# A change to a kernel

A Trainium2 kernel in Tile for eight cores. Each change is traced through the code before it is run; then its result is given, and at the end why.

## The inputs

From the reference program:

~~~python
D_MODEL = 1024
BATCH = 1
SEQ = 1024
DEPTH = 2
CHUNK = 64
Q_BLOCK = 128
NORM_EPS = 1e-6
SB_HEADS = 8
SB_HEAD_DIM = 64
SB_WIDTH = SB_HEADS * SB_HEAD_DIM
POOL_WINDOWS = (2, 4, 8, 16)
POOL_GROUPS = len(POOL_WINDOWS)
POOL_WIDTH = D_MODEL - SB_WIDTH
POOL_GROUP_DIM = POOL_WIDTH // POOL_GROUPS
EVEN_IN_WIDTH = 3 * SB_WIDTH + POOL_WIDTH
EVEN_MIX_WIDTH = SB_WIDTH + POOL_WIDTH
GLA_HEADS = 4
GLA_KEY_WIDTH = D_MODEL // 2
GLA_VALUE_WIDTH = D_MODEL
GLA_KEY_DIM = GLA_KEY_WIDTH // GLA_HEADS
GLA_VALUE_DIM = GLA_VALUE_WIDTH // GLA_HEADS
GLA_GATE_RANK = 16
GLA_TAU = 16.0
ODD_IN_WIDTH = 2 * GLA_KEY_WIDTH + 2 * GLA_VALUE_WIDTH + GLA_GATE_RANK
FFN_HIDDEN = 2816
CONV_WIDTH = 3
N_EVEN = (DEPTH + 1) // 2
N_ODD = DEPTH // 2
kernel_name = "hybrid_stickbreak_pool_gla_convffn"
_drawn_inputs = setup_float32
def setup_float32(seed: int = 0) -> dict:
    key = jax.random.key(0)
    ks = jax.random.split(key, 20)
    f32 = jnp.float32
    def nrm(k, shape, scale):
        return jax.random.normal(k, shape, f32) * scale
    return {
        "x": nrm(ks[0], (BATCH, SEQ, D_MODEL), 1.0),
        "mix_norm_even": 1.0 + nrm(ks[1], (N_EVEN, D_MODEL), 0.02),
        "w_in_even": nrm(ks[2], (N_EVEN, D_MODEL, EVEN_IN_WIDTH), D_MODEL ** -0.5),
        "sb_q_gain": 1.0 + nrm(ks[3], (N_EVEN, SB_HEAD_DIM), 0.02),
        "sb_k_gain": 1.0 + nrm(ks[4], (N_EVEN, SB_HEAD_DIM), 0.02),
        "pool_w": nrm(ks[5], (N_EVEN, POOL_GROUPS, POOL_GROUP_DIM, POOL_GROUP_DIM), POOL_GROUP_DIM ** -0.5),
        "pool_scale": 1.0 + nrm(ks[6], (N_EVEN, POOL_WIDTH), 0.1),
        "w_out_even": nrm(ks[7], (N_EVEN, EVEN_MIX_WIDTH, D_MODEL), EVEN_MIX_WIDTH ** -0.5),
        "mix_norm_odd": 1.0 + nrm(ks[8], (N_ODD, D_MODEL), 0.02),
        "w_in_odd": nrm(ks[9], (N_ODD, D_MODEL, ODD_IN_WIDTH), D_MODEL ** -0.5),
        "gla_w_a2": nrm(ks[10], (N_ODD, GLA_GATE_RANK, GLA_KEY_WIDTH), GLA_GATE_RANK ** -0.5),
        "gla_b_a": nrm(ks[11], (N_ODD, GLA_KEY_WIDTH), 0.01),
        "gla_o_gain": 1.0 + nrm(ks[12], (N_ODD, GLA_VALUE_DIM), 0.02),
        "w_out_odd": nrm(ks[13], (N_ODD, GLA_VALUE_WIDTH, D_MODEL), GLA_VALUE_WIDTH ** -0.5),
        "ffn_norm": 1.0 + nrm(ks[14], (DEPTH, D_MODEL), 0.02),
        "ffn_w_up": nrm(ks[15], (DEPTH, D_MODEL, 2 * FFN_HIDDEN), D_MODEL ** -0.5),
        "ffn_conv_w": nrm(ks[16], (DEPTH, CONV_WIDTH, 2 * FFN_HIDDEN), CONV_WIDTH ** -0.5),
        "ffn_conv_b": nrm(ks[17], (DEPTH, 2 * FFN_HIDDEN), 0.01),
        "ffn_w_down": nrm(ks[18], (DEPTH, FFN_HIDDEN, D_MODEL), FFN_HIDDEN ** -0.5),
    }
def setup_float32(seed=0):
    import zlib
    import numpy as np
    out = dict(_drawn_inputs(seed))
    spreads = {}
    factors = {'mix_norm_even': 2.816,
     'sb_q_gain': 8.0,
     'sb_k_gain': 8.0,
     'mix_norm_odd': 3.473,
     'gla_b_a': 22.145,
     'gla_o_gain': 21.871,
     'ffn_norm': 2.878,
     'ffn_conv_b': 6.012}
    for name, (base, spread) in spreads.items():
        noise = np.random.default_rng([zlib.crc32(name.encode()), seed]).standard_normal(out[name].shape)
        drawn = base * np.exp(spread * noise) if base else spread * noise
        out[name] = __import__('jax').numpy.asarray(drawn.astype(out[name].dtype))
    for name, factor in factors.items():
        out[name] = (out[name] * factor).astype(out[name].dtype)
    return out
def setup_inputs():
    return {k: jnp.asarray(v).astype(jnp.bfloat16) for k, v in setup_float32(0).items()}
~~~

## The kernel

This version passes the check below. Parts that the changes do not touch are left out, as marked.

~~~python
import numpy as np
import ml_dtypes
import concourse.bass as bass
import concourse.tile as tile
from concourse import mybir
BF = mybir.dt.bfloat16
F32 = mybir.dt.float32
AF = mybir.ActivationFunctionType
OP = mybir.AluOpType
GROUPS = [list(range(8))]
D = 1024
# ... lines 12 to 18 stand in the diff
    p = np.arange(128)
    eye = np.eye(128)
    mask = np.where(p[None, :] >= p[:, None], -1.0e30, 0.0)
    blk = np.where((p[:, None] // 64) == (p[None, :] // 64), 1.0 / 64, 0.0)
    one_d = np.full((128, 128), 1.0 / 1024)
    one_v = np.full((128, 128), 1.0 / 256)
    same = (p[:, None] // 64) == (p[None, :] // 64)
    suf = np.where(same & (p[:, None] > p[None, :]), 1.0 / 16, 0.0)
    chk = np.zeros((128, 8))
    chk[:64, 0] = 1.0 / 16
    chk[64:, 1] = 1.0 / 16
    sel = np.zeros((128, 132))
    sel[p, p + 4] = 1.0
    halo = np.zeros((128, 132))
# ... lines 33 to 45 left out
        prev = (s[:, None] - 128) > (t[None, :] - w)
        out[c, :, 256:384] = prev / float(w)
        out[c, :, 384:388] = 0.0 if c == 0 else 1.0
        out[c, :, 388:396] = (np.arange(8) < c)[None, :]
    return out.astype(ml_dtypes.bfloat16)
def kernel(tc, ins, outs):
    nc = tc.nc
    out = outs[0]
    pid_p = nc.gpsimd.partition_id()
    ctab = nc.inline_tensor(_const_table(), name="ctab")
    ktab = nc.inline_tensor(_core_table(), name="ktab")
    with (
        tc.sbuf_pool(name="cst", bufs=1) as cst,
# ... lines 59 to 64 stand in the diff
        def zbank(nm="Z"):
            return pz.tile([128, 2, 512], F32, tag="Z", name=nm)
        def wtile(nm):
            return ring.tile([128, 4096], BF, tag="w", name=nm)
        rowa = cst.tile([16, 128], BF, name="rowa")
        nc.scalar.dma_start(out=rowa[0:8, :], in_=ins["mix_norm_even"][0, :].rearrange("(k p) -> k p", p=128))
        ct = cst.tile([128, 384], BF, name="ct")
        nc.scalar.dma_start(out=ct[:], in_=ctab[:, 0:384])
        ident = ct[:, 0:128]
        cmask = ct[:, 128:256]
        blk64 = ct[:, 256:384]
        nc.scalar.dma_start(out=rowa[8:9, 0:64], in_=ins["sb_q_gain"][:, :])
        nc.scalar.dma_start(out=rowa[8:9, 64:128], in_=ins["sb_k_gain"][:, :])
        mixT = cst.tile([128, 8, 132], BF, name="mixT")
        mixR = cst.tile([128, 8, 132], BF, name="mixR")
        wcomb = cst.tile([128, 8, D], BF, name="wcomb")
        kt = cst.tile([128, 400], BF, name="kt")
        xo = cst.tile([128, D], BF, name="xo")
        xh = cst.tile([4, D], BF, name="xh")
        hm = cst.tile([128, 12], F32, name="hm")
        rows = cst.tile([32, 128], BF, name="rows")
        ctb = cst.tile([128, 656], BF, name="ctb")
        ones_d = ctb[:, 0:128]
        ones_v = ctb[:, 128:256]
        sufm = ctb[:, 256:384]
        chk = ctb[:, 384:386]
        selm = ctb[:, 392:524]
        halom = ctb[:, 524:656]
# ... lines 93 to 105 stand in the diff
            wsl = ep.tile([128, 8, 320], BF, name="wsl")
            pw = ep.tile([128, 64], BF, name="pw")
            psb = ep.tile([128, 1], BF, name="psb")
            cr = [ep.tile([88, 2, 128], BF, name=f"cr{l}") for l in range(2)]
            xt = [ep.tile([128, 2, D], BF, name=f"xt{i}") for i in range(4)]
            xts = [xt[i // 2][:, i % 2, :] for i in range(8)]
            def x_load(i):
                nc.sync.dma_start(out=xt[i][:], in_=ins["x"][0, i * 256:(i + 1) * 256, :].rearrange("(b p) d -> p b d", p=128))
            x_load(0)
            x_load(1)
            nc.vector.memset(zt[:], 0.0)
            nc.vector.memset(eps[:], 1e-6)
            nc.vector.memset(mixT[:, 0, 0:4], 0.0)
            win = ins["w_in_even"][0, :, :].rearrange("(k p) c -> p k c", p=128)
# ... lines 120 to 122 left out
                nc.gpsimd.memset(xt[i][0:1, 0, 0:2], 0.0)
                x_load(i)
            nc.gpsimd.dma_start(out=wsl[:, :, 128:192], in_=win[:, :, bass.ds(pid_p * 64 + 1024, 64)])
            grp = pid_p // 2
            nc.gpsimd.dma_start(out=wsl[:, :, 192:320], in_=win[:, :, bass.ds(grp * 128 + 1536, 128)])
            nc.gpsimd.dma_start(out=kt[:], in_=ktab[bass.ds(pid_p, 1), :, :].rearrange("o p f -> p (o f)"))
            nc.gpsimd.memset(wcomb[0:1, 0, 0:2], 0.0)
            nc.gpsimd.memset(wcomb[64:65, 0, 0:2], 0.0)
            nc.sync.dma_start(out=ctb[:], in_=ctab[:, 384:1040])
            nc.sync.dma_start(out=rows[0:8, :], in_=ins["mix_norm_odd"][0, :].rearrange("(k p) -> k p", p=128))
            nc.sync.dma_start(out=rows[8:24, :], in_=ins["ffn_norm"][:, :].rearrange("l (k p) -> (l k) p", p=128))
            nc.sync.dma_start(out=rows[24:26, :], in_=ins["gla_o_gain"][0, :].rearrange("(k p) -> k p", p=128))
            for l in range(2):
# ... lines 136 to 141 stand in the diff
            nc.gpsimd.dma_start(out=pw[:], in_=ins["pool_w"][0, bass.ds(grp, 1), :, bass.ds(pid_p % 2 * 64, 64)].rearrange("g c e -> c (g e)"))
            nc.gpsimd.dma_start(out=psb[64:128, :], in_=ins["pool_scale"][0:1, bass.ds(pid_p * 64, 64)].rearrange("o c -> c o"))
            nc.gpsimd.dma_start(out=xo[:], in_=ins["x"][0, bass.ds(pid_p * 128, 128), :])
            nc.gpsimd.dma_start(out=xh[:], in_=ins["x"][0, bass.ds((pid_p + 7) % 8 * 128 + 124, 4), :])
            wu = bank(nm="warm")
            for _ in range(8):
                nc.tensor.matmul(wu[:], lhsT=zt[:, 0:128], rhs=zt[:], start=True, stop=True)
            nc.scalar.preload_act_table_set("natural_log_exp_and_others")
            def trans(i):
                junk = ep2.tile([128, D], BF, name="junk", tag="w", bufs=3)
                nc.scalar.activation(junk[:], xts[i], AF.Square, accum_out=ssq[:, i:i + 1])
                tp = bank(BF, [128, 8, 128], "tp")
                for k in range(8):
                    nc.tensor.transpose(tp[:, k, :], xts[i][:, k * 128:(k + 1) * 128], ident)
# ... lines 156 to 164 left out
            vps = bank(BF, [128, 1024], "vps")
            nc.tensor.transpose(vps[:, 0:9], rowa[0:9, :], ident[0:9, 0:9])
            nc.vector.tensor_copy(vea[:], vps[:, 0:9])
            g_b = g_even.unsqueeze(2)
            nc.vector.tensor_tensor(whi[:], wsl[:, :, 0:128], g_b.to_broadcast([128, 8, 128]), OP.mult)
            trans(2)
            trans(3)
            nc.vector.tensor_tensor(prod[:], wsl[:, :, 0:128], g_b.to_broadcast([128, 8, 128]), OP.mult)
            nc.vector.tensor_tensor(wlo[:], prod[:], whi[:], OP.subtract)
# ... lines 174 to 181 left out
            def stats(h):
                cs = slice(h * 4, h * 4 + 4)
                nc.vector.tensor_scalar(mx[:, cs], ssq[:, cs], 1.0 / 1024, 1e-6, OP.mult, OP.add)
                nc.vector.tensor_scalar(mxe[:, cs], mx[:, cs], 1e-6, None, OP.mult)
                nc.scalar.activation(rx[:, cs], mx[:, cs], AF.Ln)
                nc.scalar.activation(rx[:, cs], rx[:, cs], AF.Exp, scale=-0.5)
            def qk_mm(h):
                qk = bank(nm="qk")
# ... lines 190 to 193 left out
                nc.scalar.activation(sq[:], qk[:], AF.Square)
                return qk, sq
            def qk_norm(h, qk, sq):
                ms = bank(nm="ms")
                nc.tensor.matmul(ms[:], lhsT=blk64, rhs=sq[:], start=True, stop=False)
                for j in range(4):
                    i = h * 4 + j
                    nc.tensor.matmul(ms[:, j * 128:(j + 1) * 128], lhsT=mxe[:, i:i + 1].to_broadcast([128, 128]),
                                     rhs=ident, start=False, stop=(j == 3))
                rs = ep2.tile([128, 512], F32, name="rs")
                nc.scalar.activation(rs[:], ms[:], AF.Ln)
                nc.scalar.activation(rs[:], rs[:], AF.Exp, scale=-0.5)
                n = ep2.tile([128, 512], F32, name="n")
                nc.vector.scalar_tensor_tensor(n[:], qk[:], qk_gain, rs[:], OP.mult, OP.mult)
                nc.vector.tensor_copy(Qs[h][0:64, :], n[0:64, :])
                nc.scalar.activation(KK[h][0:64, :], n[64:128, :], AF.Copy)
                nc.vector.tensor_copy(KK[h][64:128, :], n[64:128, :])
                nc.vector.tensor_tensor(Qs[h][64:128, :], n[0:64, :], Qs[h][0:64, :], OP.subtract)
                nc.vector.tensor_tensor(Kl[h][:], n[64:128, :], KK[h][64:128, :], OP.subtract)
            def vx_mm(i):
                vp = bank(nm="vp")
                for k in range(8):
                    nc.tensor.matmul(vp[:, 0:192], lhsT=xT[i // 4][:, k, (i % 4) * 128:(i % 4) * 128 + 128], rhs=wvx[:, k, :],
                                     start=(k == 0), stop=(k == 7))
                nc.vector.tensor_scalar(vx[i][:], vp[:, 0:192], rx[:, i:i + 1], None, OP.mult)
            def att_z(i):
                n = (i + 1) * 128
                z = zbank("z")
                zf = z[:].rearrange("p a b -> p (a b)")
                q = Qs[i // 4]
                qs = slice((i % 4) * 128, (i % 4) * 128 + 128)
                for b0 in range(0, n, 512):
# ... lines 226 to 228 left out
                    nc.tensor.matmul(zf[:, b0:b1], lhsT=q[:, qs], rhs=KK[kb][:, 0:b1 - b0], start=True, stop=False)
                    nc.tensor.matmul(zf[:, b0:b1], lhsT=q[0:64, qs], rhs=Kl[kb][:, 0:b1 - b0], start=False, stop=not last)
                    if last:
                        nc.tensor.matmul(zf[:, n - 128:n], lhsT=ident, rhs=cmask, start=False, stop=True)
                f = ep2.tile([128, 1024], F32, name="f")
                fs[i] = f
                nc.scalar.activation(f[:, 0:n], zf[:, 0:n], AF.Sigmoid, scale=-0.125)
            def att_s(i):
                n = (i + 1) * 128
                f = fs[i]
                P = ep2.tile([128, 1025], F32, name="P")
                nc.vector.memset(P[:, n:n + 1], 1.0)
                nc.vector.tensor_tensor_scan(P[:, 0:n][:, ::-1], f[:, 0:n][:, ::-1], f[:, 0:n][:, ::-1], 1.0, OP.mult, OP.bypass)
                w = ep2.tile([128, 1024], BF, name="w", tag="w", bufs=3)
                nc.gpsimd.tensor_tensor(w[:, 0:n], P[:, 1:n + 1], P[:, 0:n], OP.subtract)
                ws[i] = w
            def att_t(i):
                w = ws[i]
                wp = bank(BF, [128, 8, 128], "wp")
                for j in range(i + 1):
                    nc.tensor.transpose(wp[:, j, :], w[:, j * 128:(j + 1) * 128], ident)
                wT = ep2.tile([128, 8, 128], BF, name="wT")
                nc.scalar.activation(wT[:, 0:i + 1, :], wp[:, 0:i + 1, :], AF.Copy)
                wTs[i] = wT
            def att_v(i):
                wT = wTs[i]
                op = bank(nm="op")
                for j in range(i + 1):
                    nc.tensor.matmul(op[0:64, 0:128], lhsT=vx[j][:, 0:64], rhs=wT[:, j, :], start=(j == 0), stop=(j == i))
                nc.vector.tensor_copy(mixT[0:64, i, 4:132], op[0:64, 0:128])
                if i < 7:
                    nc.vector.tensor_copy(mixT[0:64, i + 1, 0:4], op[0:64, 124:128])
            def pool_a(h):
                pl = bank(nm="pl")
# ... lines 263 to 269 left out
                nc.scalar.activation(pT[:], pl[:], AF.Copy)
                return pT
            def pool_b(h, pT):
                pq = bank(nm="pq")
                nc.tensor.matmul(pq[64:128, :], lhsT=pw[:], rhs=pT[:], start=True, stop=True)
                pqv = pq[64:128, :].rearrange("p (j t) -> p j t", j=4)
                nc.scalar.activation(mixT[64:128, h * 4:h * 4 + 4, 4:132], pqv, AF.Copy, scale=psc[64:128, :])
                m = 4 - h
                nc.scalar.activation(mixT[64:128, h * 4 + 1:h * 4 + 1 + m, 0:4], pqv[:, 0:m, 124:128], AF.Copy, scale=psc[64:128, :])
            def aux_vecs():
                vps = bank(BF, [128, 1024], "vps")
                nc.tensor.transpose(vps[:, 0:26], rows[0:26, :], ident[0:26, 0:26])
                nc.vector.tensor_copy(vec[:], vps[:, 0:26])
                for l in range(2):
                    cp = bank(BF, [128, 1024], "cp")
                    nc.tensor.transpose(cp[:, 0:88], cr[l][:, 0, :], ident[0:88, 0:88])
                    nc.tensor.transpose(cp[:, 88:176], cr[l][:, 1, :], ident[0:88, 0:88])
# ... lines 287 to 291 left out
            nc.vector.tensor_tensor(wvx[:], wsl[:, :, 128:320], g_b.to_broadcast([128, 8, 192]), OP.mult)
            stats(1)
            nc.vector.tensor_copy(psc[64:128, :], psb[64:128, :])
            nc.vector.tensor_copy(hm[:], kt[:, 384:396])
            nc.vector.tensor_scalar(xh[:], xh[:], hm[0:4, 0:1], None, OP.mult)
            qk_norm(0, qk0, sq0)
            qk1, sq1 = qk_mm(1)
            vx_mm(0)
            vx_mm(1)
            qk_norm(1, qk1, sq1)
            nc.scalar.preload_act_table_set("sigmoid_and_others")
            att_z(3)
            vx_mm(2)
            att_s(3)
            att_z(2)
# ... lines 307 to 315 stand in the diff
            vx_mm(7)
            pt0 = pool_a(0)
            att_s(6)
            att_v(3)
            att_t(2)
            att_z(5)
            pt1 = pool_a(1)
            att_v(2)
            att_s(5)
            order = [7, 6, 5, 4, 1, 0]
            for n in range(3, 9):
                if n < 6:
                    att_z(order[n])
                att_t(order[n - 3])
                if n < 6:
                    att_s(order[n])
                if n in (3, 4):
                    pool_b(n - 3, (pt0, pt1)[n - 3])
                if n >= 4:
                    att_v(order[n - 4])
                if n == 5:
# ... lines 337 to 347 stand in the diff
                    nc.tensor.matmul(ms[:, 0:n], lhsT=ones_d, rhs=sqs[:, m, :], start=(m == 0), stop=(m == 7))
                rs = lp.tile([128, n], F32, name=f"rs_{nm}", tag="rsn")
                nc.scalar.activation(rs[:], ms[:, 0:n], AF.Ln, bias=eps[:, 0:1])
                nc.scalar.activation(rs[:], rs[:], AF.Exp, scale=-0.5)
                h = lp.tile([128, 8, n], BF, name=f"h_{nm}", tag="hn")
                for m in range(8):
                    nc.vector.scalar_tensor_tensor(h[:, m, :], xres[:, m, :], gain[:, m:m + 1], rs[:], OP.mult, OP.mult)
                return h
            def up_load(l, c):
                wu = wtile(f"wu{l}_{c}")
                v = wu[:].rearrange("p (k s c) -> p k s c", k=8, s=2)
                src = ins["ffn_w_up"][l]
# ... lines 360 to 377 stand in the diff
                        uv = u[:, 0:2 * n].rearrange("p (s n) -> p s n", s=2)
                        for s in range(2):
                            for k in range(8):
                                nc.tensor.matmul(uv[:, s, :], lhsT=wu[:, k, s, tt * 128:(tt + 1) * 128], rhs=h[:, k, :], start=(k == 0), stop=(k == 7))
                        ys = []
                        for s in range(2):
                            ch = s * NT + t
                            y = lp2.tile([128, m], F32, name=f"y{s}")
                            nc.scalar.activation(y[:], uv[:, s, 2:n], AF.Identity, scale=cv[:, 88 + ch:89 + ch], bias=cv[:, 132 + ch:133 + ch])
# ... lines 387 to 401 stand in the diff
                xp = bank(nm="xp")
                ms = slice(m * 128, (m + 1) * 128)
                nc.tensor.matmul(xp[:, 0:132], lhsT=xo[:, ms], rhs=selm, start=True, stop=False)
                nc.tensor.matmul(xp[:, 0:132], lhsT=xh[0:4, ms], rhs=halom[0:4, :], start=False, stop=False)
                for r in range(8):
                    nc.tensor.matmul(xp[:, 0:132], lhsT=wcomb[:, r, ms], rhs=mixR[:, r, :], start=False, stop=(r == 7))
# ... lines 408 to 447 stand in the diff
            nc.scalar.activation(ga[:], gp[:], AF.Abs)
            nc.scalar.activation(ga[:], ga[:], AF.Exp, scale=-1.0)
# ... lines 450 to 582 stand in the diff
                    nc.tensor.matmul(xp[:, 0:130], lhsT=wos[c // 4][:, c % 4, m * 128:(m + 1) * 128], rhs=mg[:, c, :], start=(c == 0), stop=(c == 7))
# ... lines 584 to 608 stand in the diff
~~~

## The check

Each version is built for the chip and then run in the instruction-level simulator with its race detector on. The run must end, and the outputs must be finite and agree with the reference within bounds. A version can fail by a data race, a semaphore race, a deadlock, NaN or inf, wrong values, a read of memory that it has not written, or a refusal by the build. The simulator fills memory that was never written with NaN and refuses most reads of bytes that still belong to an earlier tile. Tile gives a tile its slot at its first write; tiles of one tag take their slots in the order in which the code first writes them, while other ready work may be reordered; a deadlock over slots is found when the kernel is built.

## Change 1, to the kernel above

~~~diff
--- before.py
+++ after.py
@@ -12,7 +12,7 @@
 HID = 2816
 NT = HID // 128
 E = mybir.EngineType
-ORDERED = {E.PE, E.Activation, E.DVE, E.Pool}
+ORDERED = {E.PE, E.Activation, E.DVE, E.Pool, E.SP}
 def input_shard_spec():
     return {}
 def _const_table():
@@ -59,6 +59,7 @@
         tc.sbuf_pool(name="ring", bufs=10) as ring,
         tc.psum_pool(name="ps", bufs=4) as ps,
         tc.psum_pool(name="pz", bufs=2) as pz,
+        tc.manual_schedule(engines=ORDERED),
     ):
         def bank(dt=F32, shape=None, nm="A"):
             return ps.tile(shape or [128, 512], dt, tag="A", name=nm)
@@ -93,13 +94,15 @@
         cvec = [cst.tile([128, 176], F32, name=f"cv{l}") for l in range(2)]
         vec = cst.tile([128, 26], F32, name="vec")
         g_odd, g_ffn, o_gain = vec[:, 0:8], [vec[:, 8:16], vec[:, 16:24]], vec[:, 24:26]
+        wo_in = ins["w_in_odd"][0]
+        wa = cst.tile([128, 8, 16], BF, name="wa")
+        wa2 = cst.tile([17, 512], BF, name="wa2")
         zt = cst.tile([128, 512], BF, name="zt")
         eps = cst.tile([128, 1], F32, name="eps")
         psc = cst.tile([128, 1], F32, name="psc")
         with (
             tc.sbuf_pool(name="early", bufs=1) as ep,
             tc.sbuf_pool(name="early2", bufs=2) as ep2,
-            tc.manual_schedule(engines=ORDERED),
         ):
             xT = [ep.tile([128, 8, 512], BF, name=f"xT{h}") for h in range(2)]
             ssq = ep.tile([128, 8], F32, name="ssq")
@@ -136,6 +139,9 @@
                 nc.sync.dma_start(out=cr[l][:, 0, :], in_=ins["ffn_conv_w"][l, 0:2, :].rearrange("j (t p) -> (j t) p", p=128))
                 nc.sync.dma_start(out=cr[l][0:44, 1, :], in_=ins["ffn_conv_w"][l, 2, :].rearrange("(t p) -> t p", p=128))
                 nc.sync.dma_start(out=cr[l][44:88, 1, :], in_=ins["ffn_conv_b"][l, :].rearrange("(t p) -> t p", p=128))
+            nc.sync.dma_start(out=wa[:], in_=wo_in[:, 3072:3088].rearrange("(k p) c -> p k c", p=128))
+            nc.sync.dma_start(out=wa2[0:16, :], in_=ins["gla_w_a2"][0])
+            nc.sync.dma_start(out=wa2[16:17, :], in_=ins["gla_b_a"][:, :])
             we = ins["w_out_even"]
             for s in range(2):
                 nc.sync.dma_start(out=wcomb[s * 64:(s + 1) * 64, :, :], in_=we[0, s * 512:(s + 1) * 512, :].rearrange("(r p) d -> p r d", p=64))
@@ -307,9 +313,9 @@
             vx_mm(3)
             att_s(2)
             att_z(7)
+            att_s(7)
             vx_mm(4)
             vx_mm(5)
-            att_s(7)
             att_t(3)
             att_z(6)
             vx_mm(6)
@@ -337,11 +343,13 @@
                     aux_vecs()
             nc.scalar.preload_act_table_set("natural_log_exp_and_others")
             att_v(0)
-        with tc.collective(replica_groups=GROUPS, shared_outs=[mixR[:]], sems=1) as cc:
-            (rs0,) = cc.sems
-            inc = cc.remote_dma_broadcast_einops(mixR[:], mixT[:], remote_sem=rs0, rearrange="R p S f -> S p R f")
-            cc.wait_inc(rs0, inc, acquire=[mixR[:]])
+        def alltoall(dst, src, pattern, **kw):
+            with tc.collective(replica_groups=GROUPS, shared_outs=[dst], sems=1) as cc:
+                inc = cc.remote_dma_broadcast_einops(dst, src, remote_sem=cc.sems[0], **{kw.get("kind", "rearrange"): pattern})
+                cc.wait_inc(cc.sems[0], inc, acquire=[dst])
+        alltoall(mixR[:], mixT[:], "R p S f -> S p R f")
         with tc.sbuf_pool(name="late", bufs=1) as lp, tc.sbuf_pool(name="late2", bufs=3) as lp2:
+            LNEXP, SILU = "natural_log_exp_and_others", "silu_and_others"
             def norm_h(xres, n, gain, sqs, nm):
                 ms = bank(nm="msn")
                 for m in range(8):
@@ -360,18 +368,17 @@
                 for s in range(2):
                     nc.sync.dma_start(out=v[:, :, s, :], in_=src[:, s * HID + c * 256:s * HID + (c + 1) * 256].rearrange("(k p) c -> p k c", p=128))
                 return v
-            def ffn(l, h, n, down):
+            def ffn(l, h, n, act_of, wd_load, down):
                 m = n - 2
                 cv = cvec[l]
-                wd = None
-                pend = []
+                late = []
+                def finish(t, ys):
+                    sa = lp2.tile([128, m], F32, name="sa")
+                    nc.scalar.activation(sa[:], ys[0][:], AF.Silu)
+                    nc.gpsimd.tensor_tensor(act_of(t), sa[:], ys[1][:], OP.mult)
                 for c in range(11):
                     wu = up_load(l, c)
-                    if c % 2 == 0:
-                        wd = wtile(f"wd{l}_{c}")
-                        r = min(4, NT - 2 * c)
-                        wdv = wd[:].rearrange("p (t d) -> p t d", t=4)
-                        nc.sync.dma_start(out=wdv[:, 0:r, :], in_=ins["ffn_w_down"][l, c * 256:c * 256 + r * 128, :].rearrange("(t p) d -> p t d", p=128))
+                    wd_load(c)
                     for tt in range(2):
                         t = 2 * c + tt
                         u = bank(nm="u")
@@ -387,15 +394,14 @@
                             nc.vector.scalar_tensor_tensor(y[:], uv[:, s, 1:n - 1], cv[:, 44 + ch:45 + ch], y[:], OP.mult, OP.add)
                             nc.vector.scalar_tensor_tensor(y[:], uv[:, s, 0:n - 2], cv[:, ch:ch + 1], y[:], OP.mult, OP.add)
                             ys.append(y)
-                        sa = lp2.tile([128, m], F32, name="sa")
-                        nc.scalar.activation(sa[:], ys[0][:], AF.Silu)
-                        act = lp2.tile([128, m], BF, name="act", tag="act", bufs=6)
-                        nc.gpsimd.tensor_tensor(act[:], sa[:], ys[1][:], OP.mult)
-                        pend.append((t, act, wdv[:, t % 4, :]))
-                        if len(pend) > 3:
-                            down(*pend.pop(0))
-                for a in pend:
-                    down(*a)
+                        late.append((t, ys))
+                        if t >= 1:
+                            finish(*late[t - 1])
+                        if t >= 3:
+                            down(t - 3)
+                finish(*late[NT - 1])
+                for t in range(NT - 3, NT):
+                    down(t)
             x1 = lp.tile([128, 8, 132], F32, name="x1", tag="x1")
             sq1 = lp.tile([128, 8, 132], BF, name="sq1", tag="sq")
             for m in range(8):
@@ -408,40 +414,68 @@
                 nc.vector.tensor_copy(x1[:, m, :], xp[:, 0:132])
                 nc.scalar.activation(sq1[:, m, :], xp[:, 0:132], AF.Square)
             h0 = norm_h(x1, 132, g_ffn[0], sq1, "f0")
+            nc.scalar.preload_act_table_set(SILU)
             ya = [zbank("ya"), zbank("yb")]
             for q in range(4):
                 nc.tensor.matmul(ya[q // 2][:, q % 2, 0:260], lhsT=zt[:, 0:128], rhs=zt[:, 0:260], start=True, stop=False)
             def yslice(m):
                 return ya[m // 4][:, (m // 2) % 2, (m % 2) * 130:(m % 2) * 130 + 130]
-            def down0(t, act, wd):
+            acts0, wds0 = {}, {}
+            def act0(t):
+                acts0[t] = lp2.tile([128, 130], BF, name="act", tag="act", bufs=6)
+                return acts0[t][:]
+            def wd_load0(c):
+                if c % 2 == 0:
+                    wd = wtile(f"wd0_{c}")
+                    r = min(4, NT - 2 * c)
+                    wds0[c // 2] = wd[:].rearrange("p (t d) -> p t d", t=4)
+                    nc.sync.dma_start(out=wds0[c // 2][:, 0:r, :], in_=ins["ffn_w_down"][0, c * 256:c * 256 + r * 128, :].rearrange("(t p) d -> p t d", p=128))
+            def down0(t):
                 for m in range(8):
-                    nc.tensor.matmul(yslice(m), lhsT=wd[:, m * 128:(m + 1) * 128], rhs=act[:], start=False, stop=(t == NT - 1 and m % 2 == 1))
-            ffn(0, h0, 132, down0)
+                    nc.tensor.matmul(yslice(m), lhsT=wds0[t // 4][:, t % 4, m * 128:(m + 1) * 128], rhs=acts0[t][:], start=False, stop=(t == NT - 1 and m % 2 == 1))
+            ffn(0, h0, 132, act0, wd_load0, down0)
+            nc.scalar.preload_act_table_set(LNEXP)
             x2 = lp.tile([128, 8, 130], F32, name="x2")
             sq2 = lp.tile([128, 8, 130], BF, name="sq2", tag="sq")
             for q in range(4):
-                nc.vector.tensor_tensor(x2[:, 2 * q:2 * q + 2, :], ya[q // 2][:, q % 2, 0:260].rearrange("p (a b) -> p a b", a=2),
-                                        x1[:, 2 * q:2 * q + 2, 2:132], OP.add)
-                nc.vector.tensor_scalar(x2[:, 2 * q:2 * q + 2, 0:2], x2[:, 2 * q:2 * q + 2, 0:2], hm[:, 0:1], None, OP.mult)
-                nc.scalar.activation(sq2[:, 2 * q:2 * q + 2, :], x2[:, 2 * q:2 * q + 2, :], AF.Square)
+                qs = slice(2 * q, 2 * q + 2)
+                nc.vector.tensor_tensor(x2[:, qs, :], ya[q // 2][:, q % 2, 0:260].rearrange("p (a b) -> p a b", a=2), x1[:, qs, 2:132], OP.add)
+                nc.vector.tensor_scalar(x2[:, qs, 0:2], x2[:, qs, 0:2], hm[:, 0:1], None, OP.mult)
+                nc.scalar.activation(sq2[:, qs, :], x2[:, qs, :], AF.Square)
             h1 = norm_h(x2, 130, g_odd, sq2, "m1")
-            wo_in = ins["w_in_odd"][0]
             def in_load(c0, nm):
                 wt = wtile(nm)
                 v = wt[:].rearrange("p (k c) -> p k c", k=8)
                 nc.sync.dma_start(out=v, in_=wo_in[:, c0:c0 + 512].rearrange("(k p) c -> p k c", p=128))
                 return v
-            wa = lp.tile([128, 8, 16], BF, name="wa")
-            nc.scalar.dma_start(out=wa[:], in_=wo_in[:, 3072:3088].rearrange("(k p) c -> p k c", p=128))
-            wa2 = lp.tile([17, 512], BF, name="wa2")
-            nc.scalar.dma_start(out=wa2[0:16, :], in_=ins["gla_w_a2"][0])
-            nc.scalar.dma_start(out=wa2[16:17, :], in_=ins["gla_b_a"][:, :])
+            def proj_tok(w, nm):
+                p = bank(nm=nm)
+                for k in range(8):
+                    nc.tensor.matmul(p[:], lhsT=h1[:, k, 2:130], rhs=w[:, k, :], start=(k == 0), stop=(k == 7))
+                return p
+            def proj_ch(w, t, nm):
+                p = bank(nm=nm)
+                for k in range(8):
+                    nc.tensor.matmul(p[:, 0:130], lhsT=w[:, k, t * 128:(t + 1) * 128], rhs=h1[:, k, :], start=(k == 0), stop=(k == 7))
+                return p
+            wk = in_load(512, "wk")
+            wv0 = in_load(1024, "wv0")
+            wv1 = in_load(1536, "wv1")
+            wq = in_load(0, "wq")
+            wr = [in_load(2048 + j * 512, f"wr{j}") for j in range(2)]
+            wos = []
+            for j in range(2):
+                wt = wtile(f"wo{j}")
+                v = wt[:].rearrange("p (t d) -> p t d", t=4)
+                nc.sync.dma_start(out=v, in_=ins["w_out_odd"][0, j * 512:(j + 1) * 512, :].rearrange("(t p) d -> p t d", p=128))
+                wos.append(v)
             aT = lp.tile([17, 128], BF, name="aT")
             nc.gpsimd.memset(aT[:], 1.0)
             ap_ = bank(nm="ap")
             for k in range(8):
                 nc.tensor.matmul(ap_[0:16, 0:128], lhsT=wa[:, k, :], rhs=h1[:, k, 2:130], start=(k == 0), stop=(k == 7))
             nc.vector.tensor_copy(aT[0:16, :], ap_[0:16, 0:128])
+            kp = proj_tok(wk, "kp")
             gp = bank(nm="gp")
             nc.tensor.matmul(gp[:], lhsT=aT[:], rhs=wa2[:], start=True, stop=True)
             ga = lp.tile([128, 512], F32, name="ga")
@@ -450,133 +484,102 @@
             nc.scalar.activation(ga[:], ga[:], AF.Ln, bias=1.0)
             la = lp.tile([128, 512], BF, name="la")
             nc.vector.scalar_tensor_tensor(la[:], gp[:], 0.0, ga[:], OP.min, OP.subtract)
+            vv = lp.tile([128, 1024], BF, name="vv")
+            vp0 = proj_tok(wv0, "vp")
+            nc.scalar.activation(vv[:, 0:512], vp0[:], AF.Copy)
+            dp = bank(nm="dp")
+            nc.tensor.matmul(dp[:], lhsT=sufm, rhs=la[:], start=True, stop=True)
+            ed = lp.tile([128, 512], F32, name="ed")
+            nc.scalar.activation(ed[:], dp[:], AF.Exp)
+            kd = lp.tile([128, 512], BF, name="kd")
+            nc.vector.tensor_tensor(kd[:], kp[:], ed[:], OP.mult)
             tp2 = bank(nm="tp2")
             for hd in range(4):
                 nc.tensor.matmul(tp2[:, hd * 2:hd * 2 + 2], lhsT=la[:, hd * 128:(hd + 1) * 128], rhs=chk, start=True, stop=True)
             dec = lp.tile([128, 4, 2], F32, name="dec")
             nc.scalar.activation(dec[:], tp2[:, 0:8].rearrange("p (h c) -> p h c", c=2), AF.Exp)
+            vp1 = proj_tok(wv1, "vp")
+            nc.scalar.activation(vv[:, 512:1024], vp1[:], AF.Copy)
             Pl = lp.tile([128, 4], F32, name="Pl")
             nc.vector.tensor_tensor(Pl[:], dec[:, :, 0], dec[:, :, 1], OP.mult)
-            Pr = lp.tile([128, 8, 4], F32, name="Pr")
-            with tc.collective(replica_groups=GROUPS, shared_outs=[Pr[:]], sems=1) as cc:
-                (rp,) = cc.sems
-                inc = cc.remote_dma_broadcast_einops(Pr[:], Pl[:], remote_sem=rp, repeat="R p f -> S p R f")
-                cc.wait_inc(rp, inc, acquire=[Pr[:]])
-            wk = in_load(512, "wk")
-            wv0 = in_load(1024, "wv0")
-            wv1 = in_load(1536, "wv1")
-            dp = bank(nm="dp")
-            nc.tensor.matmul(dp[:], lhsT=sufm, rhs=la[:], start=True, stop=True)
-            ed = lp.tile([128, 512], F32, name="ed")
-            nc.scalar.activation(ed[:], dp[:], AF.Exp)
-            kp = bank(nm="kp")
-            for k in range(8):
-                nc.tensor.matmul(kp[:], lhsT=h1[:, k, 2:130], rhs=wk[:, k, :], start=(k == 0), stop=(k == 7))
-            kd = lp.tile([128, 512], BF, name="kd")
-            nc.vector.tensor_tensor(kd[:], kp[:], ed[:], OP.mult)
-            vv = lp.tile([128, 1024], BF, name="vv")
-            for j, wv in enumerate((wv0, wv1)):
-                vp = bank(nm="vp")
-                for k in range(8):
-                    nc.tensor.matmul(vp[:], lhsT=h1[:, k, 2:130], rhs=wv[:, k, :], start=(k == 0), stop=(k == 7))
-                nc.scalar.activation(vv[:, j * 512:(j + 1) * 512], vp[:], AF.Copy)
+            Lo = lp.tile([128, 8, 130], BF, name="Lo")
+            Pb = Pl[:].unsqueeze(2).to_broadcast([128, 4, 2])
+            Phi = Lo[:, :, 128].rearrange("p (h s) -> p h s", s=2)
+            nc.vector.tensor_copy(Phi, Pb)
+            nc.vector.tensor_tensor(Lo[:, :, 129].rearrange("p (h s) -> p h s", s=2), Pb, Phi, OP.subtract)
             kv = [zbank("kv0"), zbank("kv1")]
-            for ch in range(2):
-                for hd in range(4):
-                    nc.tensor.matmul(kv[ch][:, hd // 2, (hd % 2) * 256:(hd % 2) * 256 + 256],
-                                     lhsT=kd[ch * 64:(ch + 1) * 64, hd * 128:(hd + 1) * 128],
-                                     rhs=vv[ch * 64:(ch + 1) * 64, hd * 256:(hd + 1) * 256], start=True, stop=True)
-            kv0 = lp.tile([128, 4, 256], F32, name="kv0s")
-            kv0p = kv[0][:].rearrange("p a (b c) -> p (a b) c", c=256)
-            kv1p = kv[1][:].rearrange("p a (b c) -> p (a b) c", c=256)
-            nc.scalar.activation(kv0[:], kv0p, AF.Copy)
-            Ll = lp.tile([128, 4, 256], BF, name="Ll")
+            kvv = [z[:].rearrange("p a (b c) -> p (a b) c", c=256) for z in kv]
+            kv0 = lp.tile([128, 4, 256], BF, name="kv0s")
+            for hp in range(2):
+                for ch in range(2):
+                    for hd in (2 * hp, 2 * hp + 1):
+                        nc.tensor.matmul(kvv[ch][:, hd, :], lhsT=kd[ch * 64:(ch + 1) * 64, hd * 128:(hd + 1) * 128],
+                                         rhs=vv[ch * 64:(ch + 1) * 64, hd * 256:(hd + 1) * 256], start=True, stop=True)
+                nc.scalar.activation(kv0[:, 2 * hp:2 * hp + 2, :], kvv[0][:, 2 * hp:2 * hp + 2, :], AF.Copy)
+                for hd in (2 * hp, 2 * hp + 1):
+                    nc.vector.scalar_tensor_tensor(Lo[:, 2 * hd:2 * hd + 2, 0:128], kv0[:, hd, :].rearrange("p (a c) -> p a c", a=2), dec[:, hd, 1:2],
+                                                   kvv[1][:, hd, :].rearrange("p (a c) -> p a c", a=2), OP.mult, OP.add)
+            nc.scalar.preload_act_table_set(SILU)
+            Li = lp.tile([128, 8, 130], BF, name="Li")
+            alltoall(Li[:], Lo[:], "R p S f -> S p R f")
+            qT = lp.tile([128, 4, 130], BF, name="qT")
+            qd = lp.tile([128, 4, 130], BF, name="qd")
+            nc.vector.memset(qT[:, :, 0:2], 0.0)
             for hd in range(4):
-                nc.vector.scalar_tensor_tensor(Ll[:, hd, :], kv0[:, hd, :], dec[:, hd, 1:2], kv1p[:, hd, :], OP.mult, OP.add)
-            Lr = lp.tile([128, 8, 1024], BF, name="Lr", tag="big")
-            with tc.collective(replica_groups=GROUPS, shared_outs=[Lr[:]], sems=1) as cc:
-                (rl,) = cc.sems
-                inc = cc.remote_dma_broadcast_einops(Lr[:], Ll[:].rearrange("p h c -> p (h c)"), remote_sem=rl, repeat="R p f -> S p R f")
-                cc.wait_inc(rl, inc, acquire=[Lr[:]])
-            rmask = hm[:, 4:12]
-            Pe = lp.tile([128, 8, 4], F32, name="Pe")
-            nc.vector.tensor_scalar(Pe[:], Pr[:], -1.0, None, OP.add)
-            nc.vector.tensor_tensor(Pe[:], Pe[:], rmask.unsqueeze(2).to_broadcast([128, 8, 4]), OP.mult)
-            nc.vector.tensor_scalar(Pe[:], Pe[:], 1.0, None, OP.add)
-            W = lp.tile([128, 8, 4], F32, name="W")
-            nc.vector.memset(W[:, 7, :], 1.0)
-            for r in range(6, -1, -1):
-                nc.vector.tensor_tensor(W[:, r, :], W[:, r + 1, :], Pe[:, r + 1, :], OP.mult)
-            nc.vector.tensor_tensor(W[:], W[:], rmask.unsqueeze(2).to_broadcast([128, 8, 4]), OP.mult)
-            dg = lp.tile([128, 7, 4, 128], BF, name="dg")
+                qp = proj_ch(wq, hd, "qp")
+                sc = 128.0 ** -0.5
+                nc.vector.tensor_scalar(qT[:, hd, 2:130], qp[:, 2:130], sc, None, OP.mult)
+                nc.vector.tensor_scalar(qd[:, hd, 0:2], qp[:, 0:2], sc, None, OP.mult)
+                nc.vector.tensor_scalar(qd[:, hd, 2:66], qp[:, 2:66], dec[:, hd, 0:1], sc, OP.mult, OP.mult)
+                nc.vector.tensor_scalar(qd[:, hd, 66:130], qp[:, 66:130], Pl[:, hd:hd + 1], sc, OP.mult, OP.mult)
+            Sx = lp.tile([128, 8, 128], F32, name="Sx")
+            So = lp.tile([128, 8, 128], BF, name="So")
+            nc.vector.memset(Sx[:, 0, :], 0.0)
+            nc.vector.memset(So[:, 0, :], 0.0)
+            Pr = lp.tile([128, 8], F32, name="Pr")
+            nc.vector.tensor_tensor(Pr[:], Li[:, :, 128], Li[:, :, 129], OP.add)
             for r in range(7):
-                for hd in range(4):
-                    nc.vector.tensor_scalar(dg[:, r, hd, :], ident, W[:, r, hd:hd + 1], None, OP.mult)
-            wq = in_load(0, "wq")
-            qT = lp.tile([128, 4, 130], BF, name="qT")
-            for hd in range(4):
-                qp = bank(nm="qp")
-                for k in range(8):
-                    nc.tensor.matmul(qp[:, 0:130], lhsT=wq[:, k, hd * 128:(hd + 1) * 128], rhs=h1[:, k, :], start=(k == 0), stop=(k == 7))
-                nc.scalar.activation(qT[:, hd, :], qp[:, 0:130], AF.Copy, scale=128.0 ** -0.5)
-            sr = lp.tile([128, 8, 130], F32, name="sr")
-            for j in range(2):
-                wr = in_load(2048 + j * 512, f"wr{j}")
-                for t in range(4):
-                    rp_ = bank(nm="rp")
-                    for k in range(8):
-                        nc.tensor.matmul(rp_[:, 0:130], lhsT=wr[:, k, t * 128:(t + 1) * 128], rhs=h1[:, k, :], start=(k == 0), stop=(k == 7))
-                    c = j * 4 + t
-                    nc.scalar.activation(sr[:, c, :], rp_[:, 0:130], AF.Silu)
-                    nc.gpsimd.tensor_scalar(sr[:, c, :], sr[:, c, :], o_gain[:, c % 2:c % 2 + 1], None, OP.mult)
-            si = zbank("si")
-            for hd in range(4):
-                for r in range(7):
-                    nc.tensor.matmul(si[:, hd // 2, (hd % 2) * 256:(hd % 2) * 256 + 256], lhsT=dg[:, r, hd, :],
-                                     rhs=Lr[:, r, hd * 256:(hd + 1) * 256], start=(r == 0), stop=(r == 6))
-            siv = si[:].rearrange("p a (b c) -> p (a b) c", c=256)
-            St = lp.tile([128, 3, 4, 256], BF, name="St")
-            oT = zbank("oT")
-            oT2 = bank(nm="oT2")
-            oT3 = bank(nm="oT3")
+                nc.vector.scalar_tensor_tensor(Sx[:, r + 1, :], Sx[:, r, :], Pr[:, r:r + 1], Li[:, r, 0:128], OP.mult, OP.add)
+            nc.vector.tensor_copy(So[:, 1:8, :], Sx[:, 1:8, :])
+            Si = lp.tile([128, 8, 128], BF, name="Si")
+            alltoall(Si[:], So[:], "R p S f -> S p R f")
+            oz = [zbank("oA"), zbank("oB")]
             def oslice(c):
                 b = c // 2
-                base = (oT[:, 0], oT[:, 1], oT2[:], oT3[:])[b]
-                return base[:, (c % 2) * 130:(c % 2) * 130 + 130]
+                return oz[b // 2][:, b % 2, (c % 2) * 130:(c % 2) * 130 + 130]
+            sr = lp.tile([128, 8, 130], F32, name="sr")
+            for c in range(8):
+                rp_ = proj_ch(wr[c // 4], c % 4, "rp")
+                nc.scalar.activation(sr[:, c, :], rp_[:, 0:130], AF.Silu)
+            for c in range(8):
+                hd, vs = c // 2, slice((c % 2) * 128, (c % 2) * 128 + 128)
+                nc.tensor.matmul(oslice(c)[:, 0:66], lhsT=kv0[:, hd, vs], rhs=qT[:, hd, 0:66], start=(c % 2 == 0), stop=False)
+                nc.tensor.matmul(oslice(c)[:, 66:130], lhsT=Lo[:, c, 0:128], rhs=qT[:, hd, 66:130], start=False, stop=False)
+            for c in range(8):
+                nc.vector.tensor_scalar(sr[:, c, :], sr[:, c, :], o_gain[:, c % 2:c % 2 + 1], None, OP.mult)
+            nc.scalar.preload_act_table_set(LNEXP)
             sqo = lp.tile([128, 8, 130], BF, name="sqo")
-            mo = [bank(nm="mo0"), bank(nm="mo1")]
             ro = lp.tile([128, 4, 130], F32, name="ro")
             mg = lp.tile([128, 8, 130], BF, name="mg")
             tg = lp.tile([128, 8, 130], F32, name="tg")
-            for hd in range(4):
-                nc.scalar.activation(St[:, 0, hd, :], siv[:, hd, :], AF.Copy)
-                nc.vector.scalar_tensor_tensor(St[:, 1, hd, :], siv[:, hd, :], dec[:, hd, 0:1], kv0[:, hd, :], OP.mult, OP.add)
-                nc.vector.scalar_tensor_tensor(St[:, 2, hd, :], siv[:, hd, :], Pl[:, hd:hd + 1], Ll[:, hd, :], OP.mult, OP.add)
-                for vh in range(2):
-                    c = hd * 2 + vh
-                    o = oslice(c)
-                    for j, (a, b) in enumerate(((0, 2), (2, 66), (66, 130))):
-                        nc.tensor.matmul(o[:, a:b], lhsT=St[:, j, hd, vh * 128:(vh + 1) * 128], rhs=qT[:, hd, a:b], start=True, stop=True)
-                    nc.scalar.activation(sqo[:, c, :], o, AF.Square)
-                mv = mo[hd // 2][:, (hd % 2) * 130:(hd % 2) * 130 + 130]
-                for vh in range(2):
-                    nc.tensor.matmul(mv, lhsT=ones_v, rhs=sqo[:, hd * 2 + vh, :], start=(vh == 0), stop=(vh == 1))
-                nc.scalar.activation(ro[:, hd, :], mv, AF.Ln, bias=eps[:, 0:1])
-                nc.scalar.activation(ro[:, hd, :], ro[:, hd, :], AF.Exp, scale=-0.5)
-                nc.vector.tensor_tensor(tg[:, 2 * hd:2 * hd + 2, :], sr[:, 2 * hd:2 * hd + 2, :], ro[:, hd:hd + 1, :].to_broadcast([128, 2, 130]), OP.mult)
-                for vh in range(2):
-                    c = hd * 2 + vh
-                    nc.vector.tensor_tensor(mg[:, c, :], oslice(c), tg[:, c, :], OP.mult)
-            wos = []
-            for j in range(2):
-                wt = wtile(f"wo{j}")
-                v = wt[:].rearrange("p (t d) -> p t d", t=4)
-                nc.sync.dma_start(out=v, in_=ins["w_out_odd"][0, j * 512:(j + 1) * 512, :].rearrange("(t p) d -> p t d", p=128))
-                wos.append(v)
+            for c in range(8):
+                nc.tensor.matmul(oslice(c), lhsT=Si[:, c, :], rhs=qd[:, c // 2, :], start=False, stop=(c % 2 == 1))
+            for b in range(4):
+                nc.scalar.activation(sqo[:, 2 * b:2 * b + 2, :], oz[b // 2][:, b % 2, 0:260].rearrange("p (a c) -> p a c", a=2), AF.Square)
+            for p in range(2):
+                mv = bank(nm="mo")
+                for b in range(2):
+                    for vh in range(2):
+                        nc.tensor.matmul(mv[:, b * 130:b * 130 + 130], lhsT=ones_v, rhs=sqo[:, p * 4 + b * 2 + vh, :], start=(b == 0 and vh == 0), stop=(b == 1 and vh == 1))
+                rv = ro[:, 2 * p:2 * p + 2, :]
+                nc.scalar.activation(rv, mv[:, 0:260].rearrange("p (a c) -> p a c", a=2), AF.Ln, bias=eps[:, 0:1])
+                nc.scalar.activation(rv, rv, AF.Exp, scale=-0.5)
+                for b in (2 * p, 2 * p + 1):
+                    cs = slice(2 * b, 2 * b + 2)
+                    nc.vector.tensor_tensor(tg[:, cs, :], sr[:, cs, :], ro[:, b:b + 1, :].to_broadcast([128, 2, 130]), OP.mult)
+                    nc.vector.tensor_tensor(mg[:, cs, :], oz[b // 2][:, b % 2, 0:260].rearrange("p (a c) -> p a c", a=2), tg[:, cs, :], OP.mult)
             x3 = lp.tile([128, 8, 130], F32, name="x3", tag="x1")
             sq3 = lp.tile([128, 8, 130], BF, name="sq3", tag="sq")
-            x3h = lp.tile([128, 8, 130], BF, name="x3h", tag="mg2")
-            x3l = lp.tile([128, 8, 130], BF, name="x3l")
             for m in range(8):
                 xp = bank(nm="xp")
                 for c in range(8):
@@ -584,25 +587,40 @@
                 nc.vector.tensor_tensor(x3[:, m, :], xp[:, 0:130], x2[:, m, :], OP.add)
                 nc.scalar.activation(sq3[:, m, :], x3[:, m, :], AF.Square)
             h2 = norm_h(x3, 130, g_ffn[1], sq3, "f1")
+            nc.scalar.preload_act_table_set(SILU)
+            x3h = lp.tile([128, 8, 130], BF, name="x3h")
+            x3l = lp.tile([128, 8, 130], BF, name="x3l")
             nc.gpsimd.tensor_copy(x3h[:], x3[:])
             nc.gpsimd.tensor_tensor(x3l[:], x3[:], x3h[:], OP.subtract)
             yo = zbank("yo")
-            for m in range(8):
-                reg = yo[:, m // 4, (m % 4) * 128:(m % 4) * 128 + 128]
-                nc.tensor.matmul(reg, lhsT=x3h[:, m, 2:130], rhs=ident, start=(m % 4 == 0), stop=False)
-                nc.tensor.matmul(reg, lhsT=x3l[:, m, 2:130], rhs=ident, start=False, stop=False)
-            def down1(t, act, wd):
-                for hf in range(2):
-                    nc.tensor.matmul(yo[:, hf, :], lhsT=act[:], rhs=wd[:, hf * 512:(hf + 1) * 512], start=False, stop=(t == NT - 1))
-            ffn(1, h2, 130, down1)
-            fin = lp.tile([128, D], BF, name="fin")
+            acts1 = lp.tile([128, NT, 128], BF, name="acts1")
+            wds1 = {}
+            def wd_chunk(hf, j):
+                wd = wtile(f"wd1_{hf}_{j}")
+                r = min(8, NT - 8 * j)
+                wds1[hf, j] = wd[:].rearrange("p (t d) -> p t d", t=8)
+                nc.sync.dma_start(out=wds1[hf, j][:, 0:r, :], in_=ins["ffn_w_down"][1, j * 1024:j * 1024 + r * 128, hf * 512:(hf + 1) * 512].rearrange("(t p) d -> p t d", p=128))
+            def wd_load1(c):
+                if c % 4 == 0:
+                    wd_chunk(0, c // 4)
+            def start1(hf):
+                for m in range(4):
+                    reg = yo[:, hf, m * 128:(m + 1) * 128]
+                    nc.tensor.matmul(reg, lhsT=x3h[:, hf * 4 + m, 2:130], rhs=ident, start=(m == 0), stop=False)
+                    nc.tensor.matmul(reg, lhsT=x3l[:, hf * 4 + m, 2:130], rhs=ident, start=False, stop=False)
+            def down1(t, hf=0):
+                if t == 0:
+                    start1(hf)
+                nc.tensor.matmul(yo[:, hf, :], lhsT=acts1[:, t, :], rhs=wds1[hf, t // 8][:, t % 8, :], start=False, stop=(t == NT - 1))
+            ffn(1, h2, 130, lambda t: acts1[:, t, :], wd_load1, down1)
+            for j in range(3):
+                wd_chunk(1, j)
+            fin = [lp.tile([128, 512], BF, name=f"fin{i}") for i in range(2)]
+            allt = [lp.tile([128, 8, 512], BF, name=f"allt{i}") for i in range(2)]
             for hf in range(2):
-                (nc.vector.tensor_copy if hf else nc.scalar.copy)(fin[:, hf * 512:(hf + 1) * 512], yo[:, hf, :])
-            allt = lp.tile([128, 2, 8, 512], BF, name="allt", tag="big")
-            alls = [allt[:, 0], allt[:, 1]]
-            with tc.collective(replica_groups=GROUPS, shared_outs=[allt[:]], sems=2) as cc:
-                for i in range(2):
-                    inc = cc.remote_dma_broadcast_einops(alls[i], fin[:, i * 512:(i + 1) * 512], remote_sem=cc.sems[i], repeat="R p f -> S p R f")
-                    cc.wait_inc(cc.sems[i], inc, acquire=[alls[i]])
-            for i in range(2):
-                nc.sync.dma_start(out=out[0, :, i * 512:(i + 1) * 512].rearrange("(r p) d -> p r d", p=128), in_=alls[i])
+                if hf == 1:
+                    for t in range(NT):
+                        down1(t, 1)
+                nc.scalar.copy(fin[hf][:], yo[:, hf, :])
+                alltoall(allt[hf][:], fin[hf][:], "R p f -> S p R f", kind="repeat")
+                nc.sync.dma_start(out=out[0, :, hf * 512:(hf + 1) * 512].rearrange("(r p) d -> p r d", p=128), in_=allt[hf][:])
~~~

### Trace

1. Hunks in order.
- `ORDERED` gains `E.SP`. `tc.manual_schedule` moves from the early block to the whole kernel.
- `wa`, `wa2` move to pool `cst` and load on sync in the early part.
- `att_s(7)` moves ahead of `vx_mm(4)` (tags f, P, w).
- `alltoall` wraps the collectives.
- `ffn` takes `act_of`, `wd_load`, `down`, and runs `finish` one trip late (tags y0, y1, sa, act, ring w).
- The odd layer exchanges 8 chunks (`Lo`→`Li`), scans over cores, and sends states back (`So`→`Si`). The output accumulates in `oz`.
- The second `ffn` keeps `acts1` and does its down product in two halves, each sent and stored separately.

2. Does the early move of `att_s(7)` run out of slots? Tag w has 3 slots: w3, w2, w7, then w6. `att_t(3)` reads w3 before `att_s(6)`. w5 needs w2, which `att_t(2)` reads before `att_s(5)`. w4 needs w7: at n=3 `att_t(7)` precedes `att_s(4)`. f has 2 slots: f7 needs f3, read in `att_s(3)`; f6 needs f2, read in `att_s(2)`. P7 needs P3, freed by the Pool subtraction of `att_s(3)`. Every release precedes the write that needs it.

3. Could strict order on SP lock against the 10-slot ring? Indices in the first `ffn`: 0 wu0, 1 wd0, 2 wu1, 3 wu2, 4 wd2, 5 wu3, 6 wu4, 7 wd4, 8 wu5, 9 wu6, 10 wd6, 11 wu7, 12 wu8, 13 wd8, 14 wu9, 15 wu10, 16 wd10.
Even if index 11 needs wd0, its last reader is `down(3)` at t=6, in c=3; index 11 is written at c=7.
Then wk..wo1 are 17 to 24, all readers of 7 to 14 earlier.
Second `ffn`: wu0 25, wd(0,0) 26, wu1..wu4 27–30, wd(0,1) 31, wu5..wu8 32–35, wd(0,2) 36, wu9, wu10 37–38. Even if index 36 needs 26 (t 0–7), its last reader is `down(7)` at t=10, c=5; 36 comes at c=8. Indices 34 and 33 replace wo1 and wo0, read before `h2`. `wd_chunk(1, j)` are 39–41, and wu3, wu4 and wd(0,1), ten tiles back, are all read by then. No wait points forward.

4. The late `finish`. At t=0 nothing; at t=1 `finish` of 0; at t=3 `finish` of 2 then `down(0)`; at t=21 `finish` of 20 and `down(18)`; afterwards `finish` of 21 and downs 19, 20, 21. So all 22 are covered, each act written first. Two y0 and two y1 are live, in 3 slots each.
Would y0 and y1 share one tag? Four live tiles in 3 slots would then lock ACT, since y1(t) precedes the Silu of t-1. But the one-slot pools hold `cv0`/`cv1` and `xt0..3`, all needed at once under differing names with no tag, so names separate tags. act: at most four live of 6.
Indices: `wds0[t // 4]` has keys 0..5 from even c; c=10 gives r=2, and t=20, 21 use rows 0 and 1. `wds1[hf, t // 8]` has r = 8, 8, 6, with 8 × 512 = 4096 elements.

5. PSUM tag A in the odd layer, 4 slots: `ap_`, `kp`, `gp`, `vp0`, then `dp`. `dp` takes the slot of `ap_`, freed by the copy to `aT`, earlier. `tp2` comes after `kd` has read `kp` and `la` has read `gp`. `vp1` follows the copy of `vp0`. Tag Z: ya, yb, kv0, kv1, oA, oB, yo. kv0 needs `ya`, last read for `x2`; oA needs kv0, last read in the `Lo` loop; yo needs oA, last read for `mg`. No cycle.

6. Written bits in `oz`. For c=0, `lhsT=kv0` on columns 0:66 has start=True and clears the bank; 66:130 then overwrites. For c=1 start is False, columns 130:260 have clear bits, so it overwrites. c=2 starts the next bank, c=7 ends bank 3. The `Si` matmuls then find every bit set over 130 columns and add, which is what the Trainium skill's PSUM page says of an unflagged matmul. `mv` follows the same plan: only b=0, vh=0 starts, and b=1 lands on clear bits. `start1(hf)` starts at m=0 only; m=1..3 overwrite and their `x3l` terms add. `start1(1)` touches only `yo[:, 1]`, while ACT copies `yo[:, 0]`, another bank.

7. kv banks: hp=0 writes heads 0 and 1, bank 0 of kv0 and of kv1; the two row halves go to different tiles. ACT reads kv0 bank 0 while PE goes on to bank 1. `scalar_tensor_tensor` has one PSUM input, `kvv[1]`. All legal. kv0 is now BF, and so is `qT`, so the matmul operands match.

8. Does the algebra hold? `"R p S f -> S p R f"` sends chunk S of core R to core S in place R. Core c thus holds chunk c of every core: `Li[:, r, 0:128]`, with the decay as high plus low part in columns 128 and 129. Chunk c is head c//2, and `Phi` is viewed as (h s), so `Pl` of head h fills 2h and 2h+1. `Sx[r+1] = Sx[r]*Pr[r] + Li[r]`: r=0 gives L0, the state that enters core 1; r=6 gives that for core 7. `So[:, s]` returns to core s, so `Si[:, c]` is the entering state for chunk c. The decay is per key, which is the partition of `qd`. Columns 0:2 get state·q, 2:66 state·dec0·q plus kv0·q, 66:130 state·Pl·q plus Lo·q, the three cases of the old `St`. `qT[:, :, 0:2]` is zeroed first, and `So[:, 0]` and `Sx[:, 0]` as well.

9. Are all bytes of `Lo` written before it is sent? Columns 0:128 by four heads of two blocks, 128 by `tensor_copy`, 129 by the subtraction. `acts1` has all 22 planes before the second half. `wa` and `wa2` rows 0:16 and 16:17 are loaded in the early part. `sr` is gained on DVE before `tg`.

10. Collectives: five exchanges, one semaphore each, where five semaphores stood before. `Lo` is read by PE while it is being sent, two reads. `fin` and `allt` are separate tiles for each half, so half 1 overwrites nothing in flight. The SP store of half 0 waits on its own exchange, and no SP load for half 1 lies behind it, as `wd_chunk(1, j)` is issued before. How the collective places its waits under `manual_schedule` is not shown, and the Trainium skill does not say.

11. Space, in bytes per partition: ring 81920; cst about 31968; late about 80914 (allt 16384, acts1 5632, x1, x2, sr, tg, Sx about 4 KB each); late2 about 6312. With `late` and `late2` open, the sum is near 201100 against the about 208 KiB that the SBUF page gives; `early` and `early2` are not counted here.

12. Table sets: Silu work follows `preload_act_table_set(SILU)`, and Ln/Exp follow `LNEXP`. Before `sr` the set is SILU, and Square, Ln and Exp come after the reload. The set name `silu_and_others` is not listed, which leaves a small doubt.

13. Weighing: no forward wait, no unwritten byte and no bit error was met. The riskiest new access is the accumulation of `Si` onto `oz` banks started once each; `start=(c % 2 == 0)` on columns 0:66, followed by matmuls that cover all 260 columns, closes it. What remains is collectives inside one ordered schedule. The forecast is a pass.

Verdict before the run: it passes the check (chance of passing: 80 in 100).

### Result

The version passed the check.

## Why change 1 passed

A near version produced NaN or inf:

~~~text
concourse.bass_interp.WorkerFailure: Worker process crashed during simulation: 1 (exit code 1), 2 (exit code 1), 4 (exit code 1), 6 (exit code 1), 7 (exit code 1)
Worker 1 raised bass_rust.NonfiniteError: Lo_1862 has 3 nan elements, 0.018028846153846156%
(The other workers' errors are in this exception's `raised`, and on stderr.)
~~~

From that version to this one:

~~~diff
--- before.py
+++ after.py
@@ -504,6 +504,8 @@
             nc.vector.tensor_tensor(Pl[:], dec[:, :, 0], dec[:, :, 1], OP.mult)
             Lo = lp.tile([128, 8, 130], BF, name="Lo")
-            nc.vector.tensor_copy(Lo[:, :, 128:130].bitcast(F32).rearrange("p (h s) o -> p h s o", s=2),
-                                  Pl[:].unsqueeze(2).unsqueeze(3).to_broadcast([128, 4, 2, 1]))
+            Pb = Pl[:].unsqueeze(2).to_broadcast([128, 4, 2])
+            Phi = Lo[:, :, 128].rearrange("p (h s) -> p h s", s=2)
+            nc.vector.tensor_copy(Phi, Pb)
+            nc.vector.tensor_tensor(Lo[:, :, 129].rearrange("p (h s) -> p h s", s=2), Pb, Phi, OP.subtract)
             kv = [zbank("kv0"), zbank("kv1")]
             kvv = [z[:].rearrange("p a (b c) -> p (a b) c", c=256) for z in kv]
@@ -535,7 +537,8 @@
             nc.vector.memset(Sx[:, 0, :], 0.0)
             nc.vector.memset(So[:, 0, :], 0.0)
-            Pr = Li[:, :, 128:130].bitcast(F32)
+            Pr = lp.tile([128, 8], F32, name="Pr")
+            nc.vector.tensor_tensor(Pr[:], Li[:, :, 128], Li[:, :, 129], OP.add)
             for r in range(7):
-                nc.vector.scalar_tensor_tensor(Sx[:, r + 1, :], Sx[:, r, :], Pr[:, r, :], Li[:, r, 0:128], OP.mult, OP.add)
+                nc.vector.scalar_tensor_tensor(Sx[:, r + 1, :], Sx[:, r, :], Pr[:, r:r + 1], Li[:, r, 0:128], OP.mult, OP.add)
             nc.vector.tensor_copy(So[:, 1:8, :], Sx[:, 1:8, :])
             Si = lp.tile([128, 8, 128], BF, name="Si")
~~~

The place most easily broken is the per-core decay `Pl`, an fp32 value that must ride in `Lo`, a BF tile whose columns 0:128 carry the state. The near version stored its raw fp32 bits over columns 128:130 with `.bitcast(F32)`. Every later access to `Lo` as BF sees two bf16 numbers. The upper half of a finite value between 0 and 1 is a finite bf16, but the lower half is leftover mantissa bits, and where the eight bits in bf16's exponent field are all ones and the rest is not zero it reads as NaN.

The message fits: 3 of 16640 is 0.018028846%, and 16640 is 128 × 130, one chunk `Lo[:, S, :]`. So the read was likely the send in `alltoall(Li[:], Lo[:], "R p S f -> S p R f")`; the message names no instruction.

`nc.vector.tensor_copy(Phi, Pb)` and the following `OP.subtract` keep this version right: column 128 holds the rounded value and column 129 the remainder, both finite in BF. `Pr` adds them again in fp32, keeping about sixteen significant bits. The deciding rule here, that the elements of `Lo` must be finite in the dtype by which they are read, is inferred from the message. A same-dtype DMA copy would probably carry the raw bytes unharmed; not run on a chip.

The trace in hindsight. The forecast was right. Steps 8 and 9 carried the relevant part: "the decay as high plus low part in columns 128 and 129", both written before the send. Neither asked why the decay was not sent as fp32 bits, and step 13 ranked the `oz` accumulation as riskiest, which the near run does not touch.

Step 4's "at most four live of 6" holds: in code order three are live at once (after `finish` of 21, acts 19, 20 and 21), and a fourth where PE has yet to run the `down` before them. Step 11's rounded parts recount, before any padding, to 80928 for late and 6240 for late2, 201056 in all. Step 4's separate tags for `y0` and `y1` were inferred from names, and step 10 left the collective's waits open; the pass settles both here, and the set name of step 12.

To carry over. When an fp32 value is packed into a bf16 tile that is then sent or read as bf16, check that each 16-bit half is a finite bf16 on its own; a rounded part plus a remainder is, raw bits need not be.
